# A change to a kernel

A Trainium2 kernel in Tile. Each change is traced through the code before it is run; then its result is given, and at the end why.

## The inputs

From the reference program:

~~~python
D_MODEL = 1024
BATCH = 1
SEQ = 512
DEPTH = 2
GRID_W = 64
CTX_LEN = 256
ATTN_HEAD_DIM = 64
ATTN_HEADS = 8
ATTN_KV_HEADS = 2
ATTN_Q_PER_KV = ATTN_HEADS // ATTN_KV_HEADS
ATTN_WIDTH = ATTN_HEADS * ATTN_HEAD_DIM
ATTN_KV_WIDTH = ATTN_KV_HEADS * ATTN_HEAD_DIM
Q_BLOCK = 128
ROPE_THETA = 10000.0
ROPE_AXIS_DIM = ATTN_HEAD_DIM // 2
GLA_HEADS = 4
GLA_DK = 64
GLA_DV = 128
GLA_K_WIDTH = GLA_HEADS * GLA_DK
GLA_V_WIDTH = GLA_HEADS * GLA_DV
GLA_GATE_RANK = 16
GLA_GATE_TEMP = 16.0
GLA_CHUNK = 64
SGU_GROUPS = 4
SGU_CHUNK = 128
SGU_WIDTH = 512
SGU_GROUP_DIM = SGU_WIDTH // SGU_GROUPS
DEEPNORM_ALPHA = (2 * DEPTH) ** 0.25
DEEPNORM_BETA = (8 * DEPTH) ** -0.25
EPS = 1e-6
SPLIT_SIZES = (
    ATTN_WIDTH, ATTN_KV_WIDTH, ATTN_KV_WIDTH, ATTN_WIDTH,
    GLA_K_WIDTH, GLA_K_WIDTH, GLA_V_WIDTH, GLA_GATE_RANK, GLA_GATE_RANK,
    GLA_V_WIDTH,
    SGU_WIDTH, SGU_WIDTH, SGU_WIDTH,
    D_MODEL, D_MODEL, D_MODEL,
)
PROJ_WIDTH = sum(SPLIT_SIZES)
def setup_inputs(seed: int = 0) -> dict:
    key = jax.random.key(seed)
    ks = iter(jax.random.split(key, 32))
    def nrm(shape, s):
        return jax.random.normal(next(ks), shape, jnp.float32) * s
    L, D = DEPTH, D_MODEL
    return {
        "x": nrm((BATCH, SEQ, D), 1.0),
        "c": nrm((BATCH, D), 1.0),
        "ctx": nrm((BATCH, CTX_LEN, D), 1.0),
        "c_ctx": nrm((D,), 1.0),
        "w_ada": nrm((L, D, 3 * D), 0.5 * D ** -0.5),
        "b_ada": nrm((L, 3 * D), 0.02),
        "w_in": nrm((L, D, PROJ_WIDTH), D ** -0.5),
        "attn_q_norm": 1.0 + nrm((L, ATTN_HEAD_DIM), 0.02),
        "attn_k_norm": 1.0 + nrm((L, ATTN_HEAD_DIM), 0.02),
        "gla_a2_f": nrm((L, GLA_GATE_RANK, GLA_K_WIDTH), GLA_GATE_RANK ** -0.5),
        "gla_ab_f": nrm((L, GLA_K_WIDTH), 0.1),
        "gla_a2_b": nrm((L, GLA_GATE_RANK, GLA_K_WIDTH), GLA_GATE_RANK ** -0.5),
        "gla_ab_b": nrm((L, GLA_K_WIDTH), 0.1),
        "gla_o_norm": 1.0 + nrm((L, GLA_DV), 0.02),
        "sgu_ln_g": 1.0 + nrm((L, SGU_WIDTH), 0.02),
        "sgu_ln_b": nrm((L, SGU_WIDTH), 0.02),
        "sgu_w": nrm((L, SGU_GROUPS, SGU_CHUNK, SGU_CHUNK), SGU_CHUNK ** -0.5),
        "sgu_b": 1.0 + nrm((L, SGU_GROUPS, SGU_CHUNK), 0.02),
        "w_br_attn": nrm((L, ATTN_WIDTH, D), ATTN_WIDTH ** -0.5 * DEEPNORM_BETA),
        "w_br_gla": nrm((L, GLA_V_WIDTH, D), GLA_V_WIDTH ** -0.5 * DEEPNORM_BETA),
        "w_br_sgu": nrm((L, SGU_WIDTH, D), SGU_WIDTH ** -0.5 * DEEPNORM_BETA),
        "w_out": nrm((L, D, D), D ** -0.5 * DEEPNORM_BETA),
        "post_ln_g": 1.0 + nrm((L, D), 0.02),
        "post_ln_b": nrm((L, D), 0.02),
    }
def setup_inputs(seed=0):
    import zlib
    import numpy as np
    out = dict(_drawn_inputs(seed))
    spreads = {}
    factors = {'ctx': 8.0,
     'c_ctx': 8.0,
     'b_ada': 8.0,
     'attn_q_norm': 8.0,
     'attn_k_norm': 8.0,
     'gla_a2_f': 8.0,
     'gla_ab_f': 8.0,
     'gla_a2_b': 8.0,
     'gla_ab_b': 8.0,
     'gla_o_norm': 64.0,
     'sgu_ln_g': 130.654,
     'sgu_ln_b': 119.783,
     'sgu_b': 125.952,
     'w_br_attn': 8.0}
    for name, (base, spread) in spreads.items():
        noise = np.random.default_rng([zlib.crc32(name.encode()), seed]).standard_normal(out[name].shape)
        drawn = base * np.exp(spread * noise) if base else spread * noise
        out[name] = __import__('jax').numpy.asarray(drawn.astype(out[name].dtype))
    for name, factor in factors.items():
        out[name] = (out[name] * factor).astype(out[name].dtype)
    return out
~~~

## The kernel

This version passes the check below. Parts that the changes do not touch are left out, as marked.

~~~python
from contextlib import ExitStack
import numpy as np
import concourse.bass as bass
import concourse.tile as tile
from concourse import mybir
from concourse._compat import with_exitstack
from concourse.masks import make_identity
F32 = mybir.dt.float32
F32R = mybir.dt.float32r
I32 = mybir.dt.int32
AF = mybir.ActivationFunctionType
ALU = mybir.AluOpType
AX = mybir.AxisListType
PSUM = bass.MemoryType.PSUM
NL, NCX, D = 512, 256, 1024
NT = NL + NCX
ALPHA = 4.0 ** 0.25
EPS = 1e-6
C_AQ, C_AK, C_AG = 0, 512, 768
C_GQ, C_GK, C_GV, C_GG = 1280, 1536, 1792, 2336
C_SU, C_SV, C_SG = 2848, 3360, 3872
C_MA, C_MG, C_MS = 4384, 5408, 6432
class Sched:
    LAT = {"PEACT": 197, "PEDVE": 196, "PEPOOL": 224, "ACTPE": 280, "ACTDVE": 140, "ACTPOOL": 172, "DVEPE": 215,
           "DVEACT": 130, "DVEPOOL": 160, "POOLPE": 160, "POOLACT": 120, "POOLDVE": 66}
    TABLE = {"Exp": "e", "Ln": "l", "Silu": "u", "Sigmoid": "g"}
    def __init__(self, nc):
        self.nc = nc
        self.ops = []
        self.tiles = {}
        self.tags = {}
        self.state = {}
        self.masks = {}
        self.bias = 0.0
        self.floor = -1e9
        self.label = "start"
        for n, e in (("PE", nc.tensor), ("ACT", nc.scalar), ("DVE", nc.vector), ("POOL", nc.gpsimd), ("SP", nc.sync)):
            setattr(self, n, _Eng(self, n, e))
    def tile(self, pool, shape, dt, tag, bufs, name, space):
        t = pool.tile(shape, dt, tag=tag, bufs=bufs, name=name)
        row = 1
        for d in shape[1:]:
            row *= d
        key = (space, tag)
        lst = self.tags.setdefault(key, (bufs, []))[1]
        self.tiles[t.tensor.name] = (row, key, len(lst), space)
        lst.append(t.tensor.name)
        return t
    def region(self, ap):
        name = ap.tensor.name
        if name not in self.tiles:
            return None
        row, _, _, space = self.tiles[name]
        p0, f0 = divmod(ap.offset, row)
        dims = ap.ap
        q = 0
        for i in range(p0 // 32, (p0 + dims[0][1] - 1) // 32 + 1):
            q |= 1 << i
        m = self.masks.get(dims[1:])
        if m is None:
            m = 1
            for st, n in reversed(dims[1:]):
                if st:
# ... lines 64 to 67 left out
        m <<= f0
        if space == "PS":
            q, m = 1, 1
        return name, q, m
    def record(self, eng, fn, outs, ins, cost, table=None, dens=0.0):
# ... lines 73 to 76 left out
        for name, q, m in rd:
            names.add(name)
            W, R = self.state.setdefault(name, ([], []))
            psum = self.tiles[name][3] == "PS"
            deps.update(j for j, q2, m2 in (W + R if psum else W) if q & q2 and m & m2)
        for name, q, m in wr:
            names.add(name)
            W, R = self.state.setdefault(name, ([], []))
            deps.update(j for j, q2, m2 in W + R if q & q2 and m & m2)
            W[:] = [x for x in W if x[1] & ~q or x[2] & ~m]
            R[:] = [x for x in R if x[1] & ~q or x[2] & ~m]
            W.append((i, q, m))
        for name, q, m in rd:
            self.state[name][1].append((i, q, m))
# ... lines 91 to 93 left out
    def alt(self, *ways):
        fns, costs = {}, {}
        for p, meth, k in ways:
            real = getattr(p.e, meth)
            outs = [k["out"]]
            ins = [v for q, v in k.items() if isinstance(v, bass.AP) and q != "out"]
            fns[p.n] = lambda real=real, k=k: real(**k)
            costs[p.n] = _cost(p.n, meth, outs, ins, k)
        return self.record(tuple(fns), fns, outs, ins, costs)
    def order(self):
# ... lines 104 to 139 left out
        def missing(i):
            for t in ops[i][3]:
                if t not in have:
                    yield t
        def can(i):
            need = {}
            for t in missing(i):
                k, idx = place[t]
                need.setdefault(k, []).append(idx)
            for k, l in need.items():
                if sorted(l) != list(range(alloc[k], alloc[k] + len(l))) or live[k] + len(l) > self.tags[k][0]:
                    return k
            return None
        def push(i):
            k = can(i)
            if k is not None:
                parked.setdefault(k, []).append(i)
                return
            for e in ops[i][0] if isinstance(ops[i][0], tuple) else (ops[i][0],):
                heapq.heappush(later[e], (at[i], i))
        def unpark(k):
            for i in parked.pop(k, []):
                push(i)
# ... lines 163 to 166 left out
        while done < n:
            best = None
            for e in engs:
                L, R = later[e], ready[e]
# ... lines 171 to 185 left out
            R, L = ready[e], later[e]
# ... lines 187 to 294 left out
    SWITCH = 400.0
    AHEAD = 5000.0
    TICK, COLS, WARM = 10240 / 3, 3060.0, 5500.0
    def issue(self):
        for i in self.order():
            fn = self.ops[i][1]
            (fn[self.gone[i]] if isinstance(fn, dict) else fn)()
            yield i
class _Eng:
    def __init__(self, sched, name, eng):
        self.s, self.n, self.e = sched, name, eng
    def __getattr__(self, meth):
        real = getattr(self.e, meth)
        s, n = self.s, self.n
        def call(*a, **k):
            aps = [x for x in a if isinstance(x, bass.AP)]
            outs, ins = [], []
            if "out" in k:
                outs.append(k["out"])
            else:
                outs.append(aps.pop(0))
            if isinstance(k.get("accum_out"), bass.AP):
                outs.append(k["accum_out"])
            ins = aps + [v for q, v in k.items() if isinstance(v, bass.AP) and q not in ("out", "accum_out")]
            return s.record(n, lambda: real(*a, **k), outs, ins, _cost(n, meth, outs, ins, k), _table(n, k), _dens(n, ins, k))
        return call
def _dens(n, ins, k):
    if n != "PE":
        return 0.0
    d = ins[0].ap[0][1] / 128.0
    return 0.7 * d if "tile_position" in k else d
def _table(n, k):
    f = str(k.get("func", "")).split(".")[-1]
    return Sched.TABLE.get(f) if n == "ACT" else None
def _cost(n, meth, outs, ins, k):
    o = outs[0]
    sz = 1
    for _, c in o.ap[1:]:
        sz *= c
    if n == "PE":
        if meth == "transpose":
            return 56.0 if ins[0].dtype == F32R else 109.0
        m = 1
        for _, c in ins[0].ap[1:]:
            m *= c
        if ins[0].dtype == F32R:
            return max(sz / 2.4 + 2.5, 0.84 * m)
        if "tile_position" in k:
            return 17.0 + 0.4 * sz
        return max(4 * sz / 2.4, 1.68 * m) + 4
    ptr = sum(isinstance(k.get(q), bass.AP) for q in ("scale", "bias", "scalar", "scalar1", "scalar2"))
    if n == "ACT":
        return 0.8333 * sz + (50 if str(ins[0].space).endswith(bass.MemoryType.PSUM) else 93) + 94.0 * ptr + (93.0 if len(outs) > 1 else 0)
    if n == "DVE":
        psum = any(str(x.space).endswith(bass.MemoryType.PSUM) for x in ins + outs)
        if meth == "reciprocal":
            return 8 * sz / 0.96 + 60
        if meth == "tensor_reduce" or meth == "bn_stats":
            sz = 1
            for _, c in ins[0].ap[1:]:
                sz *= c
        if meth in ("tensor_copy", "tensor_scalar", "memset") and not psum:
            return (sz / 2 + 64) / 0.96 + 62.0 * ptr
        return (sz + 64) / 0.96 + 62.0 * ptr
    if n == "POOL":
        if k.get("op") == ALU.pow:
            return 165.0 * sz + 300
        if meth == "tensor_tensor":
            return 2.08 * sz + 115
        if meth == "scalar_tensor_tensor":
            return 1.4 * sz + 95
        if meth == "memset":
            return 0.5 * sz + 50
        return 3.4 * sz + 150
    b = 4
    for _, c in o.ap:
        b *= c
    return b / 335.0
@with_exitstack
def kernel_body(ctx: ExitStack, tc: tile.TileContext, A, out, dbg=None):
    nc = tc.nc
    sc = Sched(nc)
    ACT, DVE, POOL, PE, SP = sc.ACT, sc.DVE, sc.POOL, sc.PE, sc.SP
    const = ctx.enter_context(tc.tile_pool(name="const", bufs=1))
    sb = ctx.enter_context(tc.tile_pool(name="sb", bufs=1))
    psp = ctx.enter_context(tc.tile_pool(name="psp", bufs=1, space=PSUM))
    dram = ctx.enter_context(tc.tile_pool(name="dram", bufs=1, space=bass.MemoryType.DRAM))
    BUFS = {"hl": 2, "hc": 2, "raw": 3, "hi": 5, "lo": 5, "S3": 8, "F3": 3, "Q2": 4, "sm": 6, "sg": 4, "sf": 4, "pas": 2}
    def T(tag, shape, dt=F32, name=None):
        return sc.tile(sb, shape, dt, tag, BUFS.get(tag, 1), name or tag, "SB")
    def PS(tag, shape, dt=F32):
        return sc.tile(psp, shape, dt, tag, 2, tag, "PS")
    def lab(x):
        sc.label = x
    def C(shape, dt=F32, name=None):
        return sc.tile(const, shape, dt, "c_" + name, 1, name, "SB")
    def dump(key, ap):
        if dbg is not None and key in dbg:
            SP.dma_start(out=dbg[key], in_=ap)
    def act(out, in_, func=AF.Copy, **kw):
        return ACT.activation(out=out, in_=in_, func=func, **kw)
    def tt(eng, out, in0, in1, op):
        return eng.tensor_tensor(out=out, in0=in0, in1=in1, op=op)
    def ts(eng, out, in0, s1, op0, s2=None, op1=None):
        if op1 is None:
            return eng.tensor_scalar(out=out, in0=in0, scalar1=s1, scalar2=None, op0=op0)
        return eng.tensor_scalar(out=out, in0=in0, scalar1=s1, scalar2=s2, op0=op0, op1=op1)
    def stt(eng, out, in0, s, in1, op0, op1):
        return eng.scalar_tensor_tensor(out=out, in0=in0, scalar=s, in1=in1, op0=op0, op1=op1)
    def f(ap):
        return ap.bitcast(F32)
    ident = C([128, 128], F32, name="ident")
    POOL.memset(ident, 0.0)
    POOL.affine_select(out=ident, in_=ident, pattern=[[-1, 128]], compare_op=ALU.not_equal, fill=1.0, base=0, channel_multiplier=1)
    identr = C([128, 128], F32R, name="identr")
    DVE.tensor_copy(identr, ident)
    mhalf = C([128, 16], F32, name="mhalf")
    POOL.memset(mhalf, -0.5)
    one = C([128, 1], F32, name="one")
    POOL.memset(one, 1.0)
    pk = C([128, 68], F32, name="pk")
    SP.dma_start(out=pk, in_=A["pk"])
    ccr, sel = pk[:, 0:16].rearrange("p (j k) -> p j k", j=2), pk[:, 16:20]
    bcols = [pk[:, 20:44], pk[:, 44:68]]
    masks = C([128, 6, 32], F32, name="masks")
    scv = C([128, 8, 32], F32, name="scv")
    def rsqrt_(dst, src, n, scale, eps=EPS):
        ts(POOL, dst, src, scale, ALU.mult, eps, ALU.add)
        tt(POOL, dst, dst, mhalf[:, 0:n], ALU.pow)
    def tta(out, in0, in1, op):
        k = dict(out=out, in0=in0, in1=in1, op=op)
        return sc.alt((DVE, "tensor_tensor", k), (POOL, "tensor_tensor", k))
    def split(hi, lo, src):
        act(hi, src)
        tta(lo, src, f(hi), ALU.subtract)
    def evac(out, in_):
        sc.bias -= EV
        sc.alt((ACT, "activation", dict(out=out, in_=in_, func=AF.Copy)), (DVE, "tensor_copy", dict(out=out, in_=in_)))
        sc.bias += EV
    def D_(name, shape):
        t = dram.tile(shape, F32, name=name)
        n = 1
        for d in shape:
            n *= d
        sc.tiles[t.tensor.name] = (n, ("DR", name), 0, "DR")
        sc.tags[("DR", name)] = (1, [t.tensor.name])
        return t
    CUT = 672
    FILL, GPROJ, EV = 8000.0, 4000.0, 20000.0
    WB = 20000.0
    def wgroup(src, nkb, c0, n):
        tiles = []
        for q in range(nkb // 2):
            if True:
                sc.bias -= WB
                raw = T("raw", [128, 2, n])
                SP.dma_start(
                    out=raw, in_=src[q * 256:(q + 1) * 256, c0:c0 + n].rearrange("(k p) n -> p k n", p=128)
                )
                hi = T("hi", [128, 2, n], F32R)
                lo = T("lo", [128, 2, n], F32R)
                split(hi, lo, raw)
                sc.bias += WB
            tiles += [(hi[:, 0], lo[:, 0]), (hi[:, 1], lo[:, 1])]
        return tiles
    def mm3(ps, L, R, first, last):
        PE.matmul(ps, L[0], R[0], start=first, stop=False)
        PE.matmul(ps, L[0], R[1], start=False, stop=False)
        PE.matmul(ps, L[1], R[0], start=False, stop=last)
    def cm(wt, o, m, X, seg, tag="p"):
        n = SEG[seg][0]
        ps = PS(tag, [128, n])[0:m]
        nk = len(wt)
        for k in range(nk):
            W = (wt[k][0][:, o:o + m], wt[k][1][:, o:o + m])
            mm3(ps, W, (X[seg][0](k), X[seg][1](k)) if callable(X[seg][0]) else (X[seg][0][:, k, :], X[seg][1][:, k, :]), k == 0, k == nk - 1)
        return ps
    def tm(wt, o, n, X, t, tag="p"):
        seg, off = ("c", t * 128) if t < 2 else ("l", (t - 2) * 128)
        ps = PS(tag, [128, n])
        nk = len(wt)
        for k in range(nk):
            W = (wt[k][0][:, o:o + n], wt[k][1][:, o:o + n])
            mm3(ps, (X[seg][0][:, k, off:off + 128], X[seg][1][:, k, off:off + 128]), W, k == 0, k == nk - 1)
        return ps
    SEG = {"l": (NL, NCX), "c": (NCX, 0)}
    def sl(seg):
        return slice(SEG[seg][1], SEG[seg][1] + SEG[seg][0])
    def ada_step(l, ca, cb, R, tag=("S3",) * 4):
        if len(tag) == 4:
            w = []
            for j, c in enumerate((ca, cb)):
                for h in range(2):
                    t = T(tag[2 * j + h], [128, 4, 128], name="wada")
                    SP.dma_start(out=t, in_=A["w_ada"][l, 512 * h:512 * h + 512, c:c + 128].rearrange("(k p) n -> p k n", p=128))
                    w.append(t)
        else:
            t = T(tag, [128, 2, 8, 128], name="wada")
            for i, c in enumerate((ca, cb)):
                SP.dma_start(out=t[:, i], in_=A["w_ada"][l, :, c:c + 128].rearrange("(k p) n -> p k n", p=128))
            w = [t[:, j // 2, 4 * (j % 2):4 * (j % 2) + 4] for j in range(4)]
        ps = PS("pt", [128, 128])
        for kk in range(4):
            for j in range(4):
                PE.matmul(ps[32 * j:32 * j + 32, :], scv[:, kk + 4 * (j % 2), :], w[j][:, kk, :],
                          start=(kk == 0), stop=(kk == 3), tile_position=(0, 32 * j))
        act(R, ps)
    def ada_col(l, kb, svec, bcol, tag=("S3",) * 4):
        R = T("Q2", [128, 128], name="R")
        ada_step(l, kb * 128, 1024 + kb * 128, R, tag)
        ps = PS("pt", [128, 4])
        PE.matmul(ps, R, sel, start=True, stop=True)
        ts(DVE, svec[:, kb, 0:2], ps[:, 0:2], bcol[:, kb:kb + 1], ALU.add)
        ts(DVE, svec[:, kb, 2:4], ps[:, 2:4], bcol[:, 8 + kb:9 + kb], ALU.add, 1.0, ALU.add)
    def ada_gate_rows(l, i, Rg):
        ada_step(l, 2048 + 256 * i, 2048 + 256 * i + 128, Rg[:, i])
    def ada_gate(Rg, gate, gb, selg):
        for i in range(4):
            ps = PS("pt", [128, 2, 2, 128])
            for st in range(2):
                for ab in range(2):
                    PE.matmul(ps[:, st, ab, :], selg[:, 2 * ab + st, :], Rg[:, i], start=True, stop=True)
            tt(DVE, gate[:, :, 256 * i:256 * i + 256], ps.rearrange("p s a n -> p s (a n)"),
               gb[:, 256 * i:256 * i + 256].unsqueeze(1).to_broadcast([128, 2, 256]), ALU.add)
    DVE.memset(scv, 0.0)
    act(scv[:, :, 0:2], ccr.rearrange("p j k -> p k j"), AF.Silu)
    x1d = D_("x1d", [NL, D])
    svecs = [C([128, 8, 4], F32, name=f"svec{l}") for l in range(2)]
    def new_h(l):
        X = {}
        for seg, tag in (("l", "hl"), ("c", "hc")):
            X[seg] = (T(tag, [128, 8, SEG[seg][0]], F32R, name=f"h{seg}h"), T(tag, [128, 8, SEG[seg][0]], F32R, name=f"h{seg}l"))
        return X
    def layer(l, X, start=None):
        full = l == 0
        segs = ["l", "c"] if full else ["l"]
        lat_t = [2, 3, 4, 5]
        all_t = [2, 3, 4, 5, 0, 1]
        q_t = all_t if full else lat_t
        NQ = NT if full else NL
        q0 = 0 if full else NCX
        def qs_(seg):
            s = sl(seg)
            return slice(s.start - q0, s.stop - q0)
        def qtile(t):
            return slice(t * 128 - q0, t * 128 - q0 + 128)
# ... lines 541 to 543 left out
        SP.dma_start(out=pkl, in_=A["pkl"][l])
# ... lines 545 to 547 left out
        pgc = pkl[:, 133:149].rearrange("p (w k) -> p w k", w=2)
        rope = [T("S3", [128, 2, 4, 64], name=f"rope{i}") for i in range(3)]
        SP.dma_start(out=rope[0], in_=A["rope"])
        for w in range(2):
            for cs in range(2):
                tta(rope[1 + w][:, cs], rope[0][:, cs], nrm[:, w].unsqueeze(1).to_broadcast([128, 4, 64]), ALU.mult)
        a2r = T("Q2", [128, 2, 256], name="a2r")
        SP.dma_start(out=a2r, in_=A["a2"][l])
        a2s = T("a2s", [128, 2, 256], F32R, name="a2s")
# ... lines 557 to 563 left out
        V = T("V", [128, 6, 2, 2, 64], F32R, name="V")
        kraw = T("S3", [128, 6, 2, 64], name="kraw")
        def ev_kv(ps, t):
            act(kraw[:, t], ps[:, 0:128].rearrange("p (h d) -> p h d", h=2))
            pv = ps[:, 128:256].rearrange("p (h d) -> p h d", h=2)
            act(V[:, t, :, 0, :], pv)
            tt(DVE, V[:, t, :, 1, :], pv, f(V[:, t, :, 0, :]), ALU.subtract)
# ... lines 571 to 653 left out
        for w, c0 in ((0, C_GK), (1, C_GQ)):
# ... lines 655 to 666 left out
        sc.bias += FILL
        def keep_cm(c0, name):
            d = D_(f"{name}{l}", [4, 128, NQ])
            for hf in range(2):
                wt = wgroup(w_in, 8, c0 + 256 * hf, 256)
                for b in range(2):
                    g = T("F3", [128, NQ], name="keep")
                    for seg in segs:
                        evac(g[:, qs_(seg)], cm(wt, 128 * b, 128, X, seg))
                    SP.dma_start(out=d[2 * hf + b], in_=g)
            return d
# ... lines 678 to 693 left out
        def queries(t, g):
            s = T("Q2", [128, 4, 2, 64], F32R, name="qs")
            act(s[:, :, 0], q[:, t, 4 * g:4 * g + 4])
            tta(s[:, :, 1], q[:, t, 4 * g:4 * g + 4], f(s[:, :, 0]), ALU.subtract)
            ps = PS("pt", [128, 4, 128], F32R)
            for h in range(4):
                PE.transpose(ps[:, h], s[:, h].rearrange("p a d -> p (a d)"), identr)
            qt = T("Q2", [128, 4, 128], F32R, name="qT")
            act(qt, f(ps))
            qTs[t, g] = qt
        def scores(t, g, pr):
# ... lines 705 to 708 left out
            if t < 2:
                S = [PS("s", [128, 2, 256])]
                P = [T("S3", [128, 2, 256], name="P")]
                heads = [(S[0][:, hh], P[0][:, hh]) for hh in range(2)]
            else:
                S = [PS("s", [128, 1, nk]) for _ in range(2)]
                P = [T("S3", [128, 1, nk], name="P") for _ in range(2)]
# ... lines 716 to 794 left out
        oT = T("T4", [128, 4, NQ], name="oT")
# ... lines 796 to 798 left out
        for pr in range(2):
# ... lines 800 to 804 left out
            E = [T("S3", [128, NT], name="Ek") for _ in range(2)]
# ... lines 806 to 814 left out
            U = {}
# ... lines 816 to 835 left out
            E = [T("S3", [128, NT], name="Eq") for _ in range(2)]
# ... lines 837 to 845 left out
            for gi in range(2):
# ... lines 847 to 850 left out
                for lv in range(8):
                    if lv == 0:
                        K = qk[:, pr, 0, gsl]
                        Q = qk[:, pr, 1, gsl]
                    else:
                        B, H = 1 << lv, 1 << (lv - 1)
                        nb = 128 // B
                        M = T("S3", [128, 2, ng * 128], name="M")
# ... lines 859 to 867 left out
                        K, Q = M[:, 0], M[:, 1]
# ... lines 869 to 918 left out
        dump(f"oT{l}", oT.rearrange("p a b -> p (a b)"))
        def ysplit(y, th, tl):
            yh = T(th, [128, 4, NQ], F32R, name="yh")
            yl = T(tl, [128, 4, NQ], F32R, name="yl")
            for b in range(4):
                for seg in segs:
                    split(yh[:, b, qs_(seg)], yl[:, b, qs_(seg)], y[:, b, qs_(seg)])
            return {s: (yh[:, :, qs_(s)], yl[:, :, qs_(s)]) for s in segs}
        def gate_mul(c0, y):
            for hf in range(2):
                wt = wgroup(w_in, 8, c0 + 256 * hf, 256)
                for b in range(2):
                    for seg in segs:
                        ps = cm(wt, 128 * b, 128, X, seg)
                        sg = T("F3", [128, NQ], name="sg")[:, 0:SEG[seg][0]]
                        act(sg, ps, AF.Silu)
                        ys = y[:, 2 * hf + b, qs_(seg)]
                        tta(ys, ys, sg, ALU.mult)
        def gate_kept(d, y):
            for b in range(4):
                g = T("S3", [128, NQ], name="kept")
                SP.dma_start(out=g, in_=d[b])
                act(g, g, AF.Silu)
                tta(y[:, b], y[:, b], g, ALU.mult)
# ... lines 943 to 958 left out
        SP.dma_start(out=lg, in_=A["sgu_ln_g"][l].partition_broadcast(128))
        SP.dma_start(out=lb, in_=A["sgu_ln_b"][l].partition_broadcast(128))
        SP.dma_start(out=bs, in_=A["sgu_b"][l].partition_broadcast(128))
        SP.dma_start(out=wsT, in_=A["sgu_wT"][l])
        ymix = T("T1", [128, 4, NQ], name="ymix")
        for t in q_t:
# ... lines 965 to 972 left out
            for g in range(4):
                PE.matmul(ps[:, g], sv[:, t, 128 * g:128 * g + 128], wsT[:, 128 * g:128 * g + 128], start=True, stop=True)
            tt(DVE, ymix[:, :, qtile(t)], ps, bs.rearrange("p (g t) -> p g t", g=4), ALU.add)
        for b in range(4):
            g = T("S3", [128, NQ], name="kept")
            SP.dma_start(out=g, in_=sud[b])
            tta(ymix[:, b], ymix[:, b], g, ALU.mult)
        gate_mul(C_SG, ymix)
        dump(f"ys{l}", ymix.rearrange("p a b -> p (a b)"))
        lab(f"{l}brA")
        mac = [T("T3", [128, 4, NQ], name="mac0"), T("T5", [128, 4, NQ], name="mac1")]
        def branch(i, Y, w_br, c_m, extra):
            for c4 in range(4):
                extra(c4)
                wm = wgroup(w_in, 8, c_m + 256 * c4, 256)
                sgs = []
                for b in range(2):
                    sg = T("F3", [128, NQ], name="sig")
                    for seg in segs:
                        act(sg[:, qs_(seg)], cm(wm, 128 * b, 128, X, seg), AF.Sigmoid)
                    sgs.append(sg)
                wb = wgroup(w_br, 4, 256 * c4, 256)
                for b in range(2):
                    blk = 2 * c4 + b
                    m = mac[blk // 4][:, blk % 4]
                    for seg in segs:
                        ps = cm(wb, 128 * b, 128, Y, seg)
                        s = qs_(seg)
                        if i == 0:
                            tt(DVE, m[:, s], ps, sgs[b][:, s], ALU.mult)
                        else:
                            tt(DVE, sgs[b][:, s], ps, sgs[b][:, s], ALU.mult)
                            tta(m[:, s], m[:, s], sgs[b][:, s], ALU.add)
        def extra_a(c4):
            if full:
                for kb in (2 * c4, 2 * c4 + 1):
                    ada_col(1, kb, svecs[1], bcols[1])
        branch(0, Ya, A["w_br_attn"][l], C_MA, extra_a)
        lab(f"{l}brG")
        Rg = T("Rg", [128, 4, 128], name="Rg")
        branch(1, ysplit(oT, "T0", "T2"), A["w_br_gla"][l], C_MG, lambda c4: ada_gate_rows(l, c4, Rg))
        lab(f"{l}ms")
        sgS = [T("T0", [128, 4, NQ], name="sgS0"), T("T2", [128, 4, NQ], name="sgS1")]
        for c4 in range(4):
            wm = wgroup(w_in, 8, C_MS + 256 * c4, 256)
            for b in range(2):
                blk = 2 * c4 + b
                for seg in segs:
                    act(sgS[blk // 4][:, blk % 4, qs_(seg)], cm(wm, 128 * b, 128, X, seg), AF.Sigmoid)
        Yh = T("T4", [128, 4, NQ], F32R, name="ysh")
        Yl = [T("S3", [128, NQ], F32R, name="ysl") for _ in range(4)]
        for b in range(4):
            for seg in segs:
                split(Yh[:, b, qs_(seg)], Yl[b][:, qs_(seg)], ymix[:, b, qs_(seg)])
        Ys = {s_: (lambda k, s_=s_: Yh[:, k, qs_(s_)], lambda k, s_=s_: Yl[k][:, qs_(s_)]) for s_ in segs}
        lab(f"{l}brS")
        Mx = {}
        for seg, tag in (("l", "hl"), ("c", "hc")):
            if seg in segs:
                n = SEG[seg][0]
                Mx[seg] = (T(tag, [128, 8, n], F32R, name=f"m{seg}h"), T(tag, [128, 8, n], F32R, name=f"m{seg}l"))
        for c4 in range(4):
            wb = wgroup(A["w_br_sgu"][l], 4, 256 * c4, 256)
            for b in range(2):
                blk = 2 * c4 + b
                for seg in segs:
                    ps = cm(wb, 128 * b, 128, Ys, seg)
                    s = qs_(seg)
                    sg = sgS[blk // 4][:, blk % 4, s]
                    m = mac[blk // 4][:, blk % 4, s]
                    tt(DVE, sg, ps, sg, ALU.mult)
                    tta(m, m, sg, ALU.add)
                    split(Mx[seg][0][:, blk], Mx[seg][1][:, blk], m)
        lab(f"{l}ada")
        gb = T("T1", [128, 3, 1024], name="gb")
        gate, gbias = gb[:, 0:2], gb[:, 2]
        SP.dma_start(out=gbias, in_=A["b_ada"][l, 2048:3072].partition_broadcast(128))
        selg = T("Q2", [128, 4, 128], name="selg")
        SP.dma_start(out=selg, in_=A["selg"])
        ada_gate(Rg, gate, gbias, selg)
        if not full:
            pg = T("T0", [128, 2, 1024], name="pg")
            SP.dma_start(out=pg[:, 0], in_=A["post_g"][l].partition_broadcast(128))
            SP.dma_start(out=pg[:, 1], in_=A["post_b"][l].partition_broadcast(128))
        if l:
            pgx = T("hc", [128, 2, 1024], name="pgx")
            SP.dma_start(out=pgx[:, 0], in_=A["post_g"][0].partition_broadcast(128))
            SP.dma_start(out=pgx[:, 1], in_=A["post_b"][0].partition_broadcast(128))
        rA = T("T3", [128, 3, 1024], name="rA")
        rB = T("T5", [128, 3, 1024], name="rB")
        r = {t: (rA if i < 3 else rB)[:, i % 3] for i, t in enumerate(q_t)}
        for t in q_t:
            src = A["ctx"][t * 128:t * 128 + 128] if t < 2 else (A["x"] if l == 0 else x1d)[(t - 2) * 128:(t - 1) * 128]
            SP.dma_start(out=r[t], in_=src)
            if l:
                tta(r[t], r[t], pgx[:, 0], ALU.mult)
                tta(r[t], r[t], pgx[:, 1], ALU.add)
        if full:
            GB = T("GB", [128, 2, 2, 8])
            sv1 = svecs[1].rearrange("p k (w s) -> p w s k", w=2)
            for st in range(2):
                tt(DVE, GB[:, st, 0], pgc[:, 0], sv1[:, 1, st], ALU.mult)
                tt(DVE, GB[:, st, 1], pgc[:, 1], sv1[:, 1, st], ALU.mult)
                tt(DVE, GB[:, st, 1], GB[:, st, 1], sv1[:, 0, st], ALU.add)
            Xn = new_h(1)
        stats = {t: T(f"st{t}", [128, 4, 6], name="st") for t in q_t}
        def finish(t):
            st = T("sf", [128, 16])
            DVE.bn_aggr(out=st[:, 12:14], in_=stats[t])
            rsqrt_(st[:, 13:14], st[:, 13:14], 1, 1.0)
            if full:
                ts(DVE, r[t], r[t], st[:, 12:13], ALU.subtract, st[:, 13:14], ALU.mult)
            if full:
                seg, off = ("c", t * 128) if t < 2 else ("l", (t - 2) * 128)
                si = 1 if t < 2 else 0
                for hf in range(2):
                    ps = PS("pt", [128, 4, 128])
                    for b in range(4):
                        k = 4 * hf + b
                        PE.transpose(ps[:, b], r[t][:, 128 * k:128 * k + 128], ident)
                    h = T("Q2", [128, 4, 128], name="hx")
                    for b in range(4):
                        g_, b_ = (GB[:, si, w, 4 * hf + b:4 * hf + b + 1] for w in range(2))
                        sc.alt((ACT, "activation", dict(out=h[:, b], in_=ps[:, b], func=AF.Identity, scale=g_, bias=b_)),
                               (DVE, "tensor_scalar", dict(out=h[:, b], in0=ps[:, b], scalar1=g_, scalar2=b_, op0=ALU.mult, op1=ALU.add)))
                    split(Xn[seg][0][:, 4 * hf:4 * hf + 4, off:off + 128], Xn[seg][1][:, 4 * hf:4 * hf + 4, off:off + 128], h)
                if t >= 2:
                    SP.dma_start(out=x1d[(t - 2) * 128:(t - 1) * 128], in_=r[t])
            else:
                nb = st[:, 14:15]
                stt(DVE, nb, st[:, 12:13], -1.0, st[:, 13:14], ALU.mult, ALU.mult)
                hs = slice(CUT, 1024)
                act(r[t][:, hs], r[t][:, hs], AF.Identity, scale=st[:, 13:14], bias=nb)
                tt(POOL, r[t][:, hs], r[t][:, hs], pg[:, 0, hs], ALU.mult)
                tt(POOL, r[t][:, hs], r[t][:, hs], pg[:, 1, hs], ALU.add)
                SP.dma_start(out=out[(t - 2) * 128:(t - 1) * 128, hs], in_=r[t][:, hs])
                hs = slice(0, CUT)
                stt(DVE, r[t][:, hs], r[t][:, hs], st[:, 12:13], pg[:, 0, hs], ALU.subtract, ALU.mult)
                stt(DVE, r[t][:, hs], r[t][:, hs], st[:, 13:14], pg[:, 1, hs], ALU.mult, ALU.add)
                SP.dma_start(out=out[(t - 2) * 128:(t - 1) * 128, hs], in_=r[t][:, hs])
        lab(f"{l}out")
        for c4 in range(4):
            wo = wgroup(A["w_out"][l], 8, 256 * c4, 256)
            cs_ = slice(256 * c4, 256 * c4 + 256)
            for t in q_t:
                ps = tm(wo, 0, 256, Mx, t)
                tmp = T("F3", [128, 256], name="otmp")
                tt(DVE, tmp, ps, gate[:, 1 if t < 2 else 0, cs_], ALU.mult)
                stt(DVE, r[t][:, cs_], r[t][:, cs_], ALPHA, tmp, ALU.mult, ALU.add)
                DVE.bn_stats(out=stats[t][:, c4], in_=r[t][:, cs_])
                if c4 == 3:
                    finish(t)
        return Xn if full else None
    X0 = new_h(0)
    def start0():
        sA, sB = PS("s", [128, 1024]), PS("s", [128, 1024])
        acc = {2: (sA[:, 0:512], sA[:, 512:768]), 3: (sB[:, 0:512], sB[:, 512:768]),
               4: (PS("p", [128, 512]), None), 5: (PS("p", [128, 512]), None)}
        Wh = [T(t_, [128, 4, 768], F32R, name="wh") for t_ in ("T0", "T1")]
        Wl = [T(t_, [128, 4, 768], F32R, name="wl") for t_ in ("T2", "T3")]
        W = [(Wh[k // 4][:, k % 4], Wl[k // 4][:, k % 4]) for k in range(8)]
        def mmt(t, k, o, ps):
            seg, off = ("c", t * 128) if t < 2 else ("l", (t - 2) * 128)
            H = (X0[seg][0][:, k, off:off + 128], X0[seg][1][:, k, off:off + 128])
            n = ps.shape[-1]
            mm3(ps, H, (W[k][0][:, o:o + n], W[k][1][:, o:o + n]), k == 0, k == 7)
        def mod(kb):
            ada_col(0, kb, svecs[0], bcols[0], ("T4", "T5", ("hi", "hi", "lo", "lo"), ("hi", "hi", "lo", "lo"))[kb % 4])
        mod(0)
        mod(1)
        for kb in range(8):
            if kb < 6:
                mod(kb + 2)
            xs = T("F3", [128, NT], name="xs")
            SP.dma_start(out=xs[:, sl("l")], in_=A["xT"][:, kb])
            SP.dma_start(out=xs[:, sl("c")], in_=A["ctxT"][:, kb])
            raw = T("S3", [128, 768], name="raw0")
            SP.dma_start(out=raw, in_=A["w_in"][0, kb * 128:kb * 128 + 128, 0:768])
            split(W[kb][0], W[kb][1], raw)
            for si, seg in enumerate(("l", "c")):
                v = xs[:, sl(seg)]
                ts(DVE, v, v, svecs[0][:, kb, 2 + si:3 + si], ALU.mult, svecs[0][:, kb, si:si + 1], ALU.add)
                split(X0[seg][0][:, kb], X0[seg][1][:, kb], v)
            for t in (2, 3, 4, 5):
                mmt(t, kb, 0, acc[t][0])
                if acc[t][1] is not None:
                    mmt(t, kb, 512, acc[t][1])
        sc.floor = len(sc.ops)
        def st_b(q, ev_kv):
            for t in (2, 3, 4, 5):
                act(q[:, t], acc[t][0].rearrange("p (h d) -> p h d", h=8))
                if acc[t][1] is not None:
                    ev_kv(acc[t][1], t)
            for t, o, n in ((4, 512, 256), (5, 512, 256), (0, 512, 256), (1, 512, 256), (0, 0, 512), (1, 0, 512)):
                ps = PS("p", [128, n])
                for k in range(8):
                    mmt(t, k, o, ps)
# ... lines 1170 to 1189 left out
def _layout(inp):
    a = {k: np.ascontiguousarray(np.asarray(v)) for k, v in inp.items()}
    c = np.ascontiguousarray
    d = {
        "xT": c(a["x"][0].T.reshape(8, 128, NL).transpose(1, 0, 2)),
        "ctxT": c(a["ctx"][0].T.reshape(8, 128, NCX).transpose(1, 0, 2)),
        "x": a["x"][0], "ctx": a["ctx"][0],
        "w_ada": a["w_ada"], "b_ada": a["b_ada"],
        "w_in": a["w_in"],
        "sgu_ln_g": a["sgu_ln_g"], "sgu_ln_b": a["sgu_ln_b"],
        "sgu_wT": c(a["sgu_w"].transpose(0, 3, 1, 2).reshape(2, 128, 512)),
        "sgu_b": a["sgu_b"].reshape(2, 512),
        "w_br_attn": a["w_br_attn"], "w_br_gla": a["w_br_gla"], "w_br_sgu": a["w_br_sgu"], "w_out": a["w_out"],
        "post_g": a["post_ln_g"], "post_b": a["post_ln_b"],
    }
    f4 = np.float32
    rep = lambda v: np.broadcast_to(v[:, None, :], (2, 128, v.shape[1]))
    cols = lambda v: v.reshape(2, -1, 128).transpose(0, 2, 1)
    d["pkl"] = c(np.concatenate([rep(a["attn_q_norm"]), rep(a["attn_k_norm"]), cols(a["gla_ab_f"]), cols(a["gla_ab_b"]),
                                 cols(a["gla_o_norm"]), cols(a["post_ln_g"]), cols(a["post_ln_b"])], axis=2))
    a2 = np.zeros((2, 4, 2, 16, 2, 256), f4)
    a2[:, :, 0, :, 0], a2[:, :, 1, :, 1] = a["gla_a2_f"][:, None], a["gla_a2_b"][:, None]
    d["a2"] = a2.reshape(2, 128, 2, 256)
    n = np.arange(NL)
    fr = f4(10000.0) ** (-np.arange(0, 32, 2, dtype=f4) / f4(32))
    ar = (n // 64).astype(f4)[:, None] * fr
    ac = (n % 64).astype(f4)[:, None] * fr
    ang = np.concatenate([ar, ar, ac, ac], axis=1).astype(f4)
    rope = np.stack([np.cos(ang), np.sin(ang)]).astype(f4)
    d["rope"] = c(rope.reshape(2, 4, 128, 64).transpose(2, 0, 1, 3))
    s, t = np.arange(128)[:, None] % 32, np.arange(32)[None, :]
    m = [2 * (s == t)] + [((s ^ t) >> (lv - 1)) == 1 for lv in range(1, 6)]
    d["masks"] = c(np.stack(m, axis=1).astype(f4))
    p = np.arange(128)
    rows = [(0, 32), (1, 33), (64, 96), (65, 97)]
    sel = np.stack([np.isin(p, r) for r in rows], axis=1).astype(f4)
    d["selg"] = c(np.repeat(sel[:, :, None], 128, axis=2))
    ba = cols(a["b_ada"])
    d["pk"] = c(np.concatenate([a["c"][0].reshape(8, 128).T, a["c_ctx"].reshape(8, 128).T, sel, ba[0], ba[1]], axis=1))
    return d
def kernel(**inputs):
    import concourse.bacc as _bacc
    import concourse.tile as _tile
    from concourse import mybir as _mybir
    from concourse.bass_utils import run_bass_kernel_spmd as _run
    nc = _bacc.Bacc("TRN2", target_bir_lowering=False, num_devices=1)
    arrays, aps = {}, {}
    for name, a in _layout(inputs).items():
        arrays[f"in_{name}_dram"] = a
        aps[name] = nc.dram_tensor(f"in_{name}_dram", a.shape, _mybir.dt.from_np(a.dtype), kind="ExternalInput").ap()
    out = nc.dram_tensor("out_0_dram", (NL, D), _mybir.dt.float32, kind="ExternalOutput").ap()
    with _tile.TileContext(nc) as tc:
        kernel_body(tc, aps, out)
    r = _run(nc, [arrays], core_ids=[0])
    return r.results[0]["out_0_dram"].reshape(1, NL, D)
~~~

## The check

Each version is built for the chip and then run in the instruction-level simulator with its race detector on. The run must end, and the outputs must be finite and agree with the reference within bounds. A version can fail by a data race, a semaphore race, a deadlock, NaN or inf, wrong values, a read of memory that it has not written, or a refusal by the build. The simulator fills memory that was never written with NaN and refuses most reads of bytes that still belong to an earlier tile. Tile gives a tile its slot at its first write; tiles of one tag take their slots in the order in which the code first writes them, while other ready work may be reordered; a deadlock over slots is found when the kernel is built.

## Change 1, to the kernel above

~~~diff
--- before.py
+++ after.py
@@ -340,7 +340,7 @@
         if ins[0].dtype == F32R:
             return max(sz / 2.4 + 2.5, 0.84 * m)
         if "tile_position" in k:
-            return 17.0 + 0.4 * sz
+            return 24.5 + 0.4 * sz
         return max(4 * sz / 2.4, 1.68 * m) + 4
     ptr = sum(isinstance(k.get(q), bass.AP) for q in ("scale", "bias", "scalar", "scalar1", "scalar2"))
     if n == "ACT":
@@ -412,10 +412,13 @@
     POOL.memset(mhalf, -0.5)
     one = C([128, 1], F32, name="one")
     POOL.memset(one, 1.0)
-    pk = C([128, 68], F32, name="pk")
+    pk = C([128, 70], F32, name="pk")
     SP.dma_start(out=pk, in_=A["pk"])
     ccr, sel = pk[:, 0:16].rearrange("p (j k) -> p j k", j=2), pk[:, 16:20]
+    sel2 = pk[:, 68:70]
     bcols = [pk[:, 20:44], pk[:, 44:68]]
+    for b_ in bcols:
+        ts(DVE, b_[:, 8:16], b_[:, 8:16], 1.0, ALU.add)
     masks = C([128, 6, 32], F32, name="masks")
     scv = C([128, 8, 32], F32, name="scv")
     def rsqrt_(dst, src, n, scale, eps=EPS):
@@ -480,46 +483,64 @@
     SEG = {"l": (NL, NCX), "c": (NCX, 0)}
     def sl(seg):
         return slice(SEG[seg][1], SEG[seg][1] + SEG[seg][0])
-    def ada_step(l, ca, cb, R, tag=("S3",) * 4):
+    def ada_col(kb, tag):
         if len(tag) == 4:
             w = []
-            for j, c in enumerate((ca, cb)):
-                for h in range(2):
-                    t = T(tag[2 * j + h], [128, 4, 128], name="wada")
-                    SP.dma_start(out=t, in_=A["w_ada"][l, 512 * h:512 * h + 512, c:c + 128].rearrange("(k p) n -> p k n", p=128))
-                    w.append(t)
+            for j in range(4):
+                t = T(tag[j], [128, 4, 128], name="wada")
+                c, h = 1024 * (j // 2) + kb * 128, j % 2
+                SP.dma_start(out=t, in_=A["w_ada"][0, 512 * h:512 * h + 512, c:c + 128].rearrange("(k p) n -> p k n", p=128))
+                w.append(t)
         else:
             t = T(tag, [128, 2, 8, 128], name="wada")
-            for i, c in enumerate((ca, cb)):
-                SP.dma_start(out=t[:, i], in_=A["w_ada"][l, :, c:c + 128].rearrange("(k p) n -> p k n", p=128))
+            for i in range(2):
+                c = 1024 * i + kb * 128
+                SP.dma_start(out=t[:, i], in_=A["w_ada"][0, :, c:c + 128].rearrange("(k p) n -> p k n", p=128))
             w = [t[:, j // 2, 4 * (j % 2):4 * (j % 2) + 4] for j in range(4)]
         ps = PS("pt", [128, 128])
         for kk in range(4):
             for j in range(4):
                 PE.matmul(ps[32 * j:32 * j + 32, :], scv[:, kk + 4 * (j % 2), :], w[j][:, kk, :],
                           start=(kk == 0), stop=(kk == 3), tile_position=(0, 32 * j))
+        R = T("Q2", [128, 128], name="R")
         act(R, ps)
-    def ada_col(l, kb, svec, bcol, tag=("S3",) * 4):
-        R = T("Q2", [128, 128], name="R")
-        ada_step(l, kb * 128, 1024 + kb * 128, R, tag)
-        ps = PS("pt", [128, 4])
-        PE.matmul(ps, R, sel, start=True, stop=True)
-        ts(DVE, svec[:, kb, 0:2], ps[:, 0:2], bcol[:, kb:kb + 1], ALU.add)
-        ts(DVE, svec[:, kb, 2:4], ps[:, 2:4], bcol[:, 8 + kb:9 + kb], ALU.add, 1.0, ALU.add)
-    def ada_gate_rows(l, i, Rg):
-        ada_step(l, 2048 + 256 * i, 2048 + 256 * i + 128, Rg[:, i])
-    def ada_gate(Rg, gate, gb, selg):
-        for i in range(4):
-            ps = PS("pt", [128, 2, 2, 128])
-            for st in range(2):
-                for ab in range(2):
-                    PE.matmul(ps[:, st, ab, :], selg[:, 2 * ab + st, :], Rg[:, i], start=True, stop=True)
-            tt(DVE, gate[:, :, 256 * i:256 * i + 256], ps.rearrange("p s a n -> p s (a n)"),
-               gb[:, 256 * i:256 * i + 256].unsqueeze(1).to_broadcast([128, 2, 256]), ALU.add)
+        ps = PS("pt", [128, 2, 2])
+        PE.matmul(ps.rearrange("p w s -> p (w s)"), R, sel, start=True, stop=True)
+        tt(DVE, svecs[0][:, :, kb], ps, bcols[0][:, kb:16:8].unsqueeze(2).to_broadcast([128, 2, 2]), ALU.add)
+    def ada_rows(l, c0, n):
+        w = []
+        for j in range(4):
+            t = T("S3", [128, 2, n], name="wada")
+            SP.dma_start(out=t, in_=A["w_ada"][l, 256 * j:256 * j + 256, c0:c0 + n].rearrange("(k p) n -> p k n", p=128))
+            w.append(t)
+        ps = PS("pt", [128, n])
+        for kk in range(2):
+            for j in range(4):
+                PE.matmul(ps[32 * j:32 * j + 32, :], scv[:, 2 * j + kk, :], w[j][:, kk, :],
+                          start=(kk == 0), stop=(kk == 1), tile_position=(0, 32 * j))
+        R = T("Q2", [128, n], name="R")
+        act(R, ps)
+        return R
+    def ada_cols(l, c0, n):
+        R = ada_rows(l, c0, n)
+        b0, nb = c0 // 128, n // 128
+        ps = PS("pt", [128, nb, 2])
+        for b in range(nb):
+            PE.matmul(ps[:, b], R[:, 128 * b:128 * b + 128], sel2, start=True, stop=True)
+        tt(DVE, svecs[l].rearrange("p w k s -> p (w k) s")[:, b0:b0 + nb], ps,
+           bcols[l][:, b0:b0 + nb].unsqueeze(2).to_broadcast([128, nb, 2]), ALU.add)
+    def ada_gate(l, c0, n, gd):
+        R = ada_rows(l, 2048 + c0, n)
+        b = T("Q2", [2, n], name="gbias")
+        SP.dma_start(out=b, in_=A["b_ada"][l, 2048 + c0:2048 + c0 + n].partition_broadcast(2))
+        ps = PS("pt", [2, n])
+        PE.matmul(ps, sel2, R, start=True, stop=True)
+        tt(DVE, b, ps, b, ALU.add)
+        SP.dma_start(out=gd[:, c0:c0 + n], in_=b)
     DVE.memset(scv, 0.0)
     act(scv[:, :, 0:2], ccr.rearrange("p j k -> p k j"), AF.Silu)
     x1d = D_("x1d", [NL, D])
-    svecs = [C([128, 8, 4], F32, name=f"svec{l}") for l in range(2)]
+    svecs = [C([128, 2, 8, 2], F32, name=f"svec{l}") for l in range(2)]
     def new_h(l):
         X = {}
         for seg, tag in (("l", "hl"), ("c", "hc")):
@@ -1005,12 +1026,15 @@
                             tta(m[:, s], m[:, s], sgs[b][:, s], ALU.add)
         def extra_a(c4):
             if full:
-                for kb in (2 * c4, 2 * c4 + 1):
-                    ada_col(1, kb, svecs[1], bcols[1])
+                for g in ((0, 1), (2, 3), (4,), (5,))[c4]:
+                    ada_cols(1, 384 * g, min(384, 2048 - 384 * g))
         branch(0, Ya, A["w_br_attn"][l], C_MA, extra_a)
         lab(f"{l}brG")
-        Rg = T("Rg", [128, 4, 128], name="Rg")
-        branch(1, ysplit(oT, "T0", "T2"), A["w_br_gla"][l], C_MG, lambda c4: ada_gate_rows(l, c4, Rg))
+        gd = D_(f"gate{l}", [2, 1024])
+        def extra_g(c4):
+            if c4 < 3:
+                ada_gate(l, 384 * c4, min(384, 1024 - 384 * c4), gd)
+        branch(1, ysplit(oT, "T0", "T2"), A["w_br_gla"][l], C_MG, extra_g)
         lab(f"{l}ms")
         sgS = [T("T0", [128, 4, NQ], name="sgS0"), T("T2", [128, 4, NQ], name="sgS1")]
         for c4 in range(4):
@@ -1044,12 +1068,9 @@
                     tta(m, m, sg, ALU.add)
                     split(Mx[seg][0][:, blk], Mx[seg][1][:, blk], m)
         lab(f"{l}ada")
-        gb = T("T1", [128, 3, 1024], name="gb")
-        gate, gbias = gb[:, 0:2], gb[:, 2]
-        SP.dma_start(out=gbias, in_=A["b_ada"][l, 2048:3072].partition_broadcast(128))
-        selg = T("Q2", [128, 4, 128], name="selg")
-        SP.dma_start(out=selg, in_=A["selg"])
-        ada_gate(Rg, gate, gbias, selg)
+        gate = T("T1", [128, 2, 1024], name="gate")
+        for st in range(2 if full else 1):
+            SP.dma_start(out=gate[:, st], in_=gd[st].partition_broadcast(128))
         if not full:
             pg = T("T0", [128, 2, 1024], name="pg")
             SP.dma_start(out=pg[:, 0], in_=A["post_g"][l].partition_broadcast(128))
@@ -1069,7 +1090,7 @@
                 tta(r[t], r[t], pgx[:, 1], ALU.add)
         if full:
             GB = T("GB", [128, 2, 2, 8])
-            sv1 = svecs[1].rearrange("p k (w s) -> p w s k", w=2)
+            sv1 = svecs[1].rearrange("p w k s -> p w s k")
             for st in range(2):
                 tt(DVE, GB[:, st, 0], pgc[:, 0], sv1[:, 1, st], ALU.mult)
                 tt(DVE, GB[:, st, 1], pgc[:, 1], sv1[:, 1, st], ALU.mult)
@@ -1137,7 +1158,7 @@
             n = ps.shape[-1]
             mm3(ps, H, (W[k][0][:, o:o + n], W[k][1][:, o:o + n]), k == 0, k == 7)
         def mod(kb):
-            ada_col(0, kb, svecs[0], bcols[0], ("T4", "T5", ("hi", "hi", "lo", "lo"), ("hi", "hi", "lo", "lo"))[kb % 4])
+            ada_col(kb, ("T4", "T5", ("hi", "hi", "lo", "lo"), ("hi", "hi", "lo", "lo"))[kb % 4])
         mod(0)
         mod(1)
         for kb in range(8):
@@ -1151,7 +1172,7 @@
             split(W[kb][0], W[kb][1], raw)
             for si, seg in enumerate(("l", "c")):
                 v = xs[:, sl(seg)]
-                ts(DVE, v, v, svecs[0][:, kb, 2 + si:3 + si], ALU.mult, svecs[0][:, kb, si:si + 1], ALU.add)
+                ts(DVE, v, v, svecs[0][:, 1, kb, si:si + 1], ALU.mult, svecs[0][:, 0, kb, si:si + 1], ALU.add)
                 split(X0[seg][0][:, kb], X0[seg][1][:, kb], v)
             for t in (2, 3, 4, 5):
                 mmt(t, kb, 0, acc[t][0])
@@ -1223,9 +1244,9 @@
     p = np.arange(128)
     rows = [(0, 32), (1, 33), (64, 96), (65, 97)]
     sel = np.stack([np.isin(p, r) for r in rows], axis=1).astype(f4)
-    d["selg"] = c(np.repeat(sel[:, :, None], 128, axis=2))
+    sel2 = np.stack([p % 32 == 0, p % 32 == 1], axis=1).astype(f4)
     ba = cols(a["b_ada"])
-    d["pk"] = c(np.concatenate([a["c"][0].reshape(8, 128).T, a["c_ctx"].reshape(8, 128).T, sel, ba[0], ba[1]], axis=1))
+    d["pk"] = c(np.concatenate([a["c"][0].reshape(8, 128).T, a["c_ctx"].reshape(8, 128).T, sel, ba[0], ba[1], sel2], axis=1))
     return d
 def kernel(**inputs):
     import concourse.bacc as _bacc
~~~

### Trace

1. The hunks in order.
- `_cost`: a constant for `tile_position` matmuls changes, which alters only what `order` decides.
- `pk` grows to 70 columns. `sel2 = pk[:, 68:70]` is new, and `bcols` columns 8:16 get 1.0 added in place on DVE.
- `ada_col` is rewritten (tags `hi`, `lo`, `T4`, `T5`, `Q2`, `pt`). `ada_rows` and `ada_cols` are new and `ada_gate` is rewritten (`S3`, `Q2`, `pt`).
- `svecs` becomes `[128, 2, 8, 2]`.
- `extra_a` makes column chunks of 384. `extra_g` writes a DRAM tile `gd` of `[2, 1024]`.
- `gate` becomes `[128, 2, 1024]` under tag `T1`, loaded from `gd`. `Rg`, `selg` and the SBUF bias rows go.
- `sv1`, the `mod` call and the xs modulation take the new layout. `_layout` appends `sel2` and drops `selg`.

2. Does `pk` match its input? 16 + 4 + 24 + 24 + 2 = 70 columns, and `sel2` is last, at 68 and 69. It matches. `b_[:, 8:16]` holds `b_ada` blocks 8..15, the scale part, so the old `+ 1.0` is kept once. The old gate never read `bcols`.

3. `ada_col`: rows 0/32 carry the shift and 64/96 the scale. `sel` yields shift s0, shift s1, scale s0, scale s1, viewed as `[128, w, s]`. The destination `svecs[0][:, :, kb]` is w by s. The bias `kb:16:8` names kb and 8 + kb. The modulation reads `[:, 1, kb, si]` as scale and `[:, 0, kb, si]` as shift. Correct.

4. `ada_rows`: tile j holds weight rows 256j..256j+255, and for kk = 0, 1 the operand `scv[:, 2*j + kk, :]` is k-block 2j + kk. All eight blocks are covered. Each j writes its own 32-partition quadrant, and the PSUM notes of the Trainium skill say `first_mm` clears only the bank in the quadrants written, so the four groups are independent. Width 384 is 1536 bytes, inside one bank. `sel2` sums p%32 == 0 and p%32 == 1. `scv` was zeroed, so the other rows hold finite zeros.

5. `ada_cols` chunks: g = 0..5 give c0 = 0, 384, ..., 1920, and the last width is 2048 - 1920 = 128. Blocks are 0..2, 3..5, ..., 12..14 and 15, so all 16 are written before `GB`. `sv1` as `p w s k` fits `sv1[:, 1, st]` of 8 values.

6. Slot sizes: `S3` `[128, 2, 384]` is 3072 bytes, as `[128, NT]` is. `Q2` at 384 columns is below its 512. `gate` is 8 KiB per partition, below the 12 KiB of `ymix` in `T1`. No growth here. In `Q2` the order is R then gbias, and neither waits for a later tile.

7. Operands of `ada_gate`: `PE.matmul(ps, sel2, R)` has K 128, M 2, N 384 in fp32. DVE adds PSUM and SBUF into `b` on partitions 0..1. DMAs touch only SBUF and DRAM. Legal. In layer 1 only `gate[:, 0]` is loaded, and `gate[:, 1 if t < 2 else 0]` with t = 2..5 reads only that half.

8. Does the kernel's own reordering keep the store to `gd` ahead of its loads? `D_` registers a row of n = 2 * 1024 = 2048. `region` takes `p0, f0 = divmod(ap.offset, row)`, builds the mask from `dims[1:]`, and shifts it by f0. Lines 64 to 67 are left out; the branch reads as a mask over the non-leading dims.
- Store of chunk 0: `gd[:, 0:384]` has dims [1024, 2], [1, 384]. This gives p0 = 0, f0 = 0, q = 1 and mask bits 0..383. The 1024 step of the leading dim never enters the mask.
- Store of chunk 1: bits 384..767. Store of chunk 2: bits 768..1023.
- Load `gd[0].partition_broadcast(128)`: offset 0, 128 partitions, q = 15, bits 0..1023. It meets all three stores.
- Load `gd[1].partition_broadcast(128)`: offset 1024, f0 = 1024, bits 1024..2047. `m & m2` is zero against all three stores.
So in layer 0 no dependency is recorded from the stores to the load of row 1.

9. Do `x1d` and `keep_cm` have the same gap? `x1d[(t - 2) * 128:...]` is stored and loaded with identical offset and dims, so the masks agree. `d[2 * hf + b]` and `d[b]` likewise agree. Of the three, only `gd` is written by one pattern and read by another.

10. Does something else hold the row-1 load back? It needs the `T1` slot, held by `ymix` until its last `split` in "ms". Those splits need `Yh` in `T4`, free once `ysplit(oT)` is done early in "brG", and four `Yl` tiles in `S3`. `S3` has 8 slots in code order: wada chunks 0, 1, 2 (four each), then `Yl`. Chunk 2 takes chunk 0's slots and `Yl` takes chunk 1's. So `Yl` may be written once chunk 1's matmuls are done, while chunk 2's loads sit in the other four slots and its matmuls and store are pending.

11. Is that window real? Chunk 2 stands at c4 = 2 of "brG". In between, PE has two halves of 24 matmuls per block and segment, about 5 us each for 512 columns, while ACT needs about 1 us per such block. ACT and DVE/POOL have room to run the `ymix` splits early. `T1` is then free, and the SP load `gate[:, 1]` can be issued before the store of columns 768..1023. Most of `order` is left out, so whether its priorities do this is not certain.

12. What follows if it does? The load is then emitted before the store, so Tile orders them load first. Bytes of `gd[1]` that nobody has written are read. They would reach `gate[:, 1]`, the context rows, and layer 1 through `Xn`.

13. Weighing. Arithmetic, shapes, selectors and slots hold. The riskiest access is the row-1 load of `gd`, which no recorded dependency ties to its stores; only priorities could keep it late, and slot pressure permits it early. The forecast is a read of unwritten DRAM bytes, with a considerable chance that the unseen ordering happens to be benign.

Verdict before the run: it reads memory that it has not written, or goes out of bounds (chance of passing: 42 in 100).

### Result

The version produced NaN or inf.

~~~text
NonfiniteError: gate0_1062 has 81920 nan elements, 62.5%
~~~

## Trying a fix

Step 8 found it: `gate0_1062` is the DRAM tile `gd`. 131072 elements are 128 copies of row 1; 81920 are 128 times 640 columns, chunks 1 and 2 unstored at the load. `region` must make stores and loads of one DRAM tile meet.

~~~diff
--- before.py
+++ after.py
@@ -67,5 +67,5 @@
             self.masks[dims[1:]] = m
         m <<= f0
-        if space == "PS":
+        if space in ("PS", "DR"):
             q, m = 1, 1
         return name, q, m
~~~

Every access to a DRAM tile now has q = 1 and m = 1. The row-1 load depends on the last `gd` store, which depends on the two before it. `x1d` and the kept tiles gain extra edges, all forward in program order, and no tile grows. The remaining risk is that the changed order meets a slot deadlock in the unseen scheduler, or that another fault was hidden behind the NaN; both look small. Chance of passing: 88 in 100.

The patched version passed the check.

The pass confirms step 8's missing edge and the one-line repair; the patched version was not run on a chip. The patch cures the fault with more order than needed: stores to different slices of `x1d` or of one kept tile are now chained, and each load follows every earlier store, which gives up freedom in `order`. A mask in `region` over all dims of a DRAM access would be narrower. "chunks 1 and 2 unstored" is not proven: 640 columns also fit chunks 0 and 2, since nothing recorded ordered those stores.

## Why change 1 failed

The deciding rule comes from the kernel's own `region` and `record`: an edge exists only where `q & q2 and m & m2` is nonzero, and `dims[1:]` drops the step of 1024 that carries each `gd` store into row 1. Before the change the gate stayed in SBUF and no `gd` existed; `x1d` and `keep_cm` store and load matching slices.

On a chip (not run) the same program issues the load first and takes stale DRAM bytes into `gate[:, 1]`: real harm.

The trace in hindsight. Step 8 decided it, with step 9 showing why `x1d` and `keep_cm` are not exposed. The failure showed as NaN in the DRAM tile, which matches step 12's unwritten bytes.

Step 11 is false in "two halves of 24 matmuls per block and segment": `cm(wm, ...)` has 8 k-blocks, 24 matmuls, but `cm(wb, ...)` has 4, so 12, about 2.6 us at 512 columns by the printed `_cost`.

Step 11 foresaw a load ahead of "the store of columns 768..1023"; the 640 NaN columns show that a chunk of 384 was missing as well, columns 384..767 if the stores ran in code order.

Steps 8 and 11 leaned on left-out lines of `region` and `order`. The failure shows that the load was emitted early, and the pass with equal masks for every DRAM access bears out that the old masks missed each other.

To carry over. When a change adds a DRAM tile that is written with one access pattern and read with another, compute both masks in the kernel's own dependency tracker, the leading dimension's step included, and see that they meet.
